# A change to a kernel

A Trainium2 kernel in Tile. Each change is traced through the code before it is run; then its result is given, and at the end why.

## The inputs

From the reference program:

~~~python
D_MODEL = 1024
BATCH = 1
SEQ = 1024
DEPTH = 1
N_BRANCH = 4
MIX_W = D_MODEL // 2
RW_N = 64
RW_H = MIX_W // RW_N
RW_RANK_W = 64
RW_RANK_A = 64
RW_RANK_G = 128
RW_GN_EPS = 64e-5
RW_COLS = 3 * MIX_W + RW_RANK_W + RW_RANK_A + RW_RANK_G
ML_H = 4
ML_DV = MIX_W // ML_H
ML_DK = ML_DV // 2
ML_CHUNK = 64
ML_COLS = 2 * ML_H * ML_DK + 2 * MIX_W + 4 * ML_H
LRU_BLOCKS = 8
LRU_BW = MIX_W // LRU_BLOCKS
LRU_CONV = 4
RG_C = 8.0
LRU_COLS = 2 * MIX_W
HG_D = 128
HG_H = MIX_W // HG_D
HG_CHUNK = 64
HG_COLS = 5 * MIX_W
D_FF = 2816
FFN_CONV = 3
NEG_BIG = -1e30
IN_SPLITS = (RW_COLS, ML_COLS, LRU_COLS, HG_COLS, N_BRANCH * D_MODEL)
N_IN = sum(IN_SPLITS)
kernel_name = "hybrid_rwkv7_mlstm_rglru_hgrn2_encoder"
_first_inputs = setup_inputs
_narrow_inputs = setup_inputs
~~~

The reference program's inputs, by name, type and shape:

~~~text
x: float32 [1, 1024, 1024]
c: float32 [1, 1024]
ada_w: float32 [1, 1024, 6144]
ada_b: float32 [1, 6144]
norm1_g: float32 [1, 1024]
w_in: float32 [1, 1024, 11024]
rw_mu: float32 [1, 1792]
rw_w0: float32 [1, 2, 512]
rw_w2: float32 [1, 2, 64, 512]
rw_a0: float32 [1, 2, 512]
rw_a2: float32 [1, 2, 64, 512]
rw_g2: float32 [1, 128, 512]
rw_kk: float32 [1, 512]
rw_ka: float32 [1, 512]
rw_rk: float32 [1, 8, 64]
rw_lnw: float32 [1, 512]
rw_lnb: float32 [1, 512]
ml_ibias: float32 [1, 2, 4]
ml_fbias: float32 [1, 2, 4]
ml_norm: float32 [1, 512]
lru_conv_w: float32 [1, 4, 512]
lru_conv_b: float32 [1, 512]
lru_wa: float32 [1, 2, 8, 64, 64]
lru_ba: float32 [1, 2, 512]
lru_wx: float32 [1, 2, 8, 64, 64]
lru_bx: float32 [1, 2, 512]
lru_lam: float32 [1, 2, 512]
hg_lb: float32 [1, 2, 512]
hg_norm: float32 [1, 512]
w_branch: float32 [1, 4, 512, 1024]
w_out: float32 [1, 1024, 1024]
norm2_g: float32 [1, 1024]
ffn_up: float32 [1, 1024, 5632]
ffn_conv_w: float32 [1, 3, 5632]
ffn_conv_b: float32 [1, 5632]
ffn_down: float32 [1, 2816, 1024]
final_g: float32 [1024]
~~~

## The kernel

This version passes the check below. Parts that the changes do not touch are left out, as marked.

~~~python
import math
from contextlib import ExitStack
from itertools import chain
import numpy as np
import concourse.bass as bass
import concourse.tile as tile
from concourse import mybir
from concourse.masks import make_identity
F32 = mybir.dt.float32
F32R = mybir.dt.float32r
U32 = mybir.dt.uint32
BF16 = mybir.dt.bfloat16
# ... lines 13 to 16 left out
P = 128
T = 1024
ADD, SUB, MUL, MAX, MIN = ALU.add, ALU.subtract, ALU.mult, ALU.max, ALU.min
class K:
# ... lines 21 to 25 left out
    def pool(self, name, bufs=1, space=None):
        if space is None:
            return self.ctx.enter_context(self.tc.tile_pool(name=name, bufs=bufs, reuse_waits="tile"))
        return self.ctx.enter_context(self.tc.tile_pool(name=name, bufs=bufs, space=space))
    def t(self, pool, shape, tag, dt=F32, **kw):
        self.n += 1
        return pool.tile(shape, dt, tag=tag, name=f"{tag}_{self.n}", **kw)
# ... lines 33 to 35 left out
    def ps(self, shape, tag=None):
        self.n += 1
        if tag is None:
            tag = self.PST[self.psturn % 2]
            self.psturn += 1
        return self.pp.tile(shape, F32, tag=tag, name=f"p{tag}_{self.n}", bufs=self.PSB[tag])
# ... lines 42 to 45 left out
        rows = self.t(wp, [P, P], f"rows{tagp}")
# ... lines 47 to 53 left out
        pt = self.ps([P, 512])
# ... lines 55 to 71 left out
        with self.tc.high_priority(offset=self.WP):
# ... lines 73 to 85 left out
    WB = {"raw": 3, "": 3, "raw_f": 1, "_f": 2}
# ... lines 87 to 102 left out
        nc.tensor.matmul(pt, lhsT=wh, rhs=uh, start=start, stop=False)
        nc.tensor.matmul(pt, lhsT=wh, rhs=ul, start=False, stop=False)
        nc.tensor.matmul(pt, lhsT=wl, rhs=uh, start=False, stop=stop)
# ... lines 106 to 110 left out
        pts = [self.ps([P, 512], tags[h]) for h in range(2)]
# ... lines 112 to 120 left out
        pt = self.ps([P, 512], self.htags[self.pturn % len(self.htags)])
# ... lines 122 to 130 left out
        src, pts, _ = pre
# ... lines 132 to 146 left out
        with self.tc.high_priority(offset=self.WP):
# ... lines 148 to 162 left out
    def split(self, src, hi, lo, hi_eng="v", lo_eng="p"):
# ... lines 164 to 182 left out
        nc.scalar.activation(e, e, AF.Exp, scale=-1.0)
        nc.scalar.activation(e, e, AF.Ln, bias=1.0)
# ... lines 185 to 293 left out
    def hg_unit(self, h, qs, fs, K2, v, o, wp):
        nc = self.nc
        NCK = T // P
# ... lines 297 to 311 left out
        def blocks(out, kt, qt):
            for c in range(NCK):
                for b in range(4):
                    t0 = c * P + 32 * b
                    mm = nc.tensor.matmul(out[32 * b:32 * b + 32, 32 * c:32 * c + 32], lhsT=kt(t0), rhs=qt(t0),
                                          start=True, stop=True, tile_position=(0, 32 * b))
            return mm
        pt = self.ps([P, 512])
# ... lines 320 to 322 left out
        for l in range(7):
            b = 1 << l
            nb = T // (2 * b)
            if l < 5:
# ... lines 327 to 333 left out
                mm = blocks(pt, lambda t: km[:, t:t + 32], lambda t: mix(Q2, t, 32, b))
                nc.vector.copy_predicated(a32, self.hgmask[:, l:l + 1, :].to_broadcast([P, NCK, 32]),
                                          pt.rearrange("p (c t) -> p c t", t=32))
            else:
                if l == 5:
                    offs = [self.ps([P, 4, P], "pc") for i in range(2)]
                for d in range(2):
                    for c in range(NCK):
                        for pr in range(P // (2 * b)):
                            base = 2 * b * pr
                            s0, t0 = (base, base + b) if d == 0 else (base + b, base)
                            mm = nc.tensor.matmul(offs[c // 4][s0:s0 + b, c % 4, t0:t0 + b],
# ... lines 346 to 350 left out
            Tn = []
            for d in range(2):
                fst, snd = (0, 1) if d == 0 else (1, 0)
# ... lines 354 to 375 left out
        for d in range(2):
# ... lines 377 to 382 left out
            st = self.t(wp, [P, NCK, P], f"hg_S{d}")
            order = list(range(NCK)) if d == 0 else list(range(NCK - 1, -1, -1))
# ... lines 385 to 406 left out
    def head_norm_T(self, o, y, wp, gcol, gate, tag, sqt="hn_sq"):
        nc = self.nc
        sq = self.t(wp, [P, 8, P], sqt)
        ss = self.t(wp, [P, 8], "hn_ss")
        nc.gpsimd.tensor_tensor(sq, o, o, op=MUL)
        nc.vector.tensor_reduce(ss, sq, axis=AX.X, op=ADD)
# ... lines 413 to 415 left out
        nc.vector.tensor_tensor(o, o, ss.unsqueeze(2).to_broadcast([P, 8, P]), op=MUL)
# ... lines 417 to 425 left out
    def ml_prep(self, ig, fg, wp, rp, dr):
        nc = self.nc
        NCK = T // P
        R = 64
# ... lines 430 to 432 left out
        nc.scalar.activation(e, e, AF.Exp, scale=-1.0)
        nc.scalar.activation(e, e, AF.Ln, bias=1.0)
# ... lines 435 to 438 left out
        gm = self.t(wp, [R, NCK], "ml_gm")
# ... lines 440 to 456 left out
        nc.vector.tensor_tensor(dec, gm, mp, op=ADD)
# ... lines 458 to 465 left out
        nc.vector.tensor_tensor(v3(w), v3(cB), gm.unsqueeze(2).to_broadcast([R, NCK, P]), op=ADD)
# ... lines 467 to 469 left out
        nc.scalar.activation(m, m, AF.Exp, scale=-1.0)
# ... lines 471 to 494 left out
    def ml_pair(self, p, qT, kT, v, hs, wp):
        nc = self.nc
        NCK = T // P
# ... lines 498 to 504 left out
        for d in range(2):
# ... lines 506 to 516 left out
            st = self.t(wp, [P, NCK, 129], f"ml_S{d}")
            order = list(range(NCK)) if d == 0 else list(range(NCK - 1, -1, -1))
            nc.gpsimd.memset(st[:, order[0], :], 0.0)
            for g in range(0, NCK - 1, 3):
                pt = self.ps([P, 512])
                cs = order[g:min(g + 3, NCK - 1)]
                for i, c in enumerate(cs):
                    for hh in range(2):
                        mm = nc.tensor.matmul(pt[64 * hh:64 * hh + 64, 129 * i:129 * i + 129],
# ... lines 526 to 533 left out
        for hh in range(2):
# ... lines 535 to 537 left out
            for d in range(2):
# ... lines 539 to 542 left out
                for c in range(NCK):
                    nc.scalar.activation(x[:, c, :], x[:, c, :], AF.Exp,
                                         bias=self.mlcol["cB"][:, c, 32 * d + h:32 * d + h + 1])
                D.append(x)
            for i in range(2):
                pt = self.ps([P, 4, P])
                for c4 in range(4):
                    sl = slice((4 * i + c4) * P, (4 * i + c4 + 1) * P)
                    mm = nc.tensor.matmul(pt[:, c4, :], lhsT=kT[r, sl], rhs=qT[r, sl], start=True, stop=True)
# ... lines 552 to 554 left out
            for d in range(2):
                num = self.t(wp, [P, NCK, 129], f"ml_num{d}")
                for g in range(0, NCK, 3):
                    n = min(3, NCK - g)
                    pt = self.ps([P, 512])
                    for i in range(n):
# ... lines 561 to 563 left out
                        mm = nc.tensor.matmul(o, lhsT=Qd[d][r, c * P:(c + 1) * P], rhs=St[d][r, c, :],
# ... lines 565 to 578 left out
    NB = 2
    def rw_params(self):
# ... lines 581 to 583 left out
        self.rw_b2 = self.t(self.cp, [P, 2, 8], "rw_b2")
        self.rw_omm = self.t(self.cp, [P, 14], "rw_omm")
        self.rw_hmu = self.t(self.cp, [P, 14], "rw_hmu")
        self.rw_sel = self.t(self.cp, [P, 4, 2], "rw_sel")
# ... lines 588 to 594 left out
        for h in range(2):
            hr = slice(64 * h, 64 * h + 64)
            nc.vector.tensor_scalar(self.rw_sel[hr, :, h], self.c("rw_rk", 0, 4)[hr], 0.5, None, op0=MUL)
    def rw_setup(self, wp):
# ... lines 599 to 604 left out
        for tl, nm in ((self.rw_mask, "k_rwm"), (self.rw_lm, "k_rwl"), (self.rw_half, "k_half")):
            nc.sync.dma_start(out=tl, in_=a[nm])
        W = P * self.NB
# ... lines 608 to 610 left out
        NC = 2 * self.NB
# ... lines 612 to 614 left out
        self.rw_turn = 0
        self.rw_M = {}
    def rw_proj(self, ct, x, wp, qb=2):
# ... lines 618 to 621 left out
        def evac(h, sl, pt):
            nc.scalar.activation(q[:, 1 + 512 * h:513 + 512 * h], pt, AF.Copy, scale=self.rw_hmu[:, ct:ct + 1])
            nc.scalar.activation(x[:, sl], pt, AF.Copy, scale=self.rw_omm[:, ct:ct + 1])
# ... lines 625 to 631 left out
    def rw_project(self, wp, extra):
        nc, a = self.nc, self.a
        NT = T // P
# ... lines 635 to 638 left out
        x = nc.scalar.activation(lor[0:64], lor[0:64], AF.Tanh)
# ... lines 640 to 642 left out
        for j in range(4):
# ... lines 644 to 652 left out
            for h in range(2):
                sl = slice(512 * h, 512 * h + 512)
# ... lines 655 to 658 left out
            for h in range(4):
                sl = slice(256 * h, 256 * h + 256)
# ... lines 661 to 672 left out
    def rw_v(self, j, wp):
        nc = self.nc
        NT = T // P
# ... lines 676 to 678 left out
        for i in range(2):
            pt = self.ps([P, 4, P], ("pc", "py")[i])
            for c in range(4):
                nc.tensor.transpose(pt[:, c, :], v[:, (4 * i + c) * P:(4 * i + c + 1) * P], self.ident)
            nc.scalar.copy(vt[:, 4 * i:4 * i + 4, :], pt)
        nc.scalar.dma_start(out=self.dV[:, :, P * j:P * j + P].rearrange("n p c -> p n c"), in_=vt)
    paturn = 0
    def pat(self):
        self.paturn += 1
        return ("pa", "pt")[self.paturn % 2]
    def rw_lin_split(self, lor, wp):
# ... lines 690 to 696 stand in the diff
            nc.scalar.dma_start(out=self.dLx[x, r, :], in_=hi[r].bitcast(F32))
            nc.scalar.dma_start(out=self.dLx[x, hs[1 - x], :], in_=lo[r].bitcast(F32))
        for x, nm in enumerate(("rw_w2", "rw_a2")):
            raw = tl("th%d" % x, F32).rearrange("p (d c) -> p d c", d=2)
            for r in hs:
# ... lines 702 to 714 stand in the diff
        W = P * NB
        if j == 0:
            self.lx = self.t(wp, [P, 2, 2, W], "rw_lx", dt=F32R)
            for d in range(2):
# ... lines 719 to 739 stand in the diff
        W = P * NB
        sl = slice(P * n0, P * n0 + W)
        rkk = self.t(wp, [P, 3, W], "rw_in", bufs=2)
        nc.sync.dma_start(out=rkk, in_=self.dIn[j, :, :, sl])
        r, k, kk = rkk[:, 0, :], rkk[:, 1, :], rkk[:, 2, :]
        sw, av = lin
        nc.gpsimd.tensor_scalar(sw, sw, 0.5, 0.5, op0=MUL, op1=ADD)
        cum = self.t(wp, [P, W], "rw_tmp", bufs=3)
        rv = slice(None) if d == 0 else slice(None, None, -1)
        nc.vector.tensor_tensor_scan(cum[:, rv], self.rw_rst, sw[:, rv], 0.0, op0=MUL, op1=ADD)
        G = sw
        nc.scalar.activation(G, cum, AF.Exp, scale=-CW)
        iG = cum
        nc.scalar.activation(iG, cum, AF.Exp, scale=CW)
# ... lines 754 to 760 stand in the diff
        hrs = [slice(0, 64), slice(64, P)]
        for h, hr in enumerate(hrs):
            nc.vector.tensor_tensor(ar[hr, :, 0, h, a0], cs(kk)[hr, :, a0], cs(G)[hr, :, a1], op=MUL)
            nc.gpsimd.tensor_copy(out=ar[hr, :, 0, h, c0], in_=cs(kk)[hr, :, c0])
            nc.vector.tensor_tensor(ar[hr, :, 1, h, :], cs(r)[hr], cs(G)[hr], op=MUL)
        nc.gpsimd.tensor_copy(out=gc, in_=cs(G)[:, :, g0])
        b = self.t(wp, [P, W], "rw_tmp", bufs=3)
        nc.vector.scalar_tensor_tensor(b, av, 1.0, kk, op0=ADD, op1=MUL)
        for h, hr in enumerate(hrs):
            nc.vector.scalar_tensor_tensor(bk[hr, :, h, :], cs(b)[hr], -0.5, cs(iG)[hr], op0=MUL, op1=MUL)
        nc.gpsimd.tensor_scalar(av, av, self.rw_kah[:, j:j + 1], self.rw_omka[:, j:j + 1], op0=MUL, op1=ADD)
        nc.gpsimd.tensor_tensor(av, av, k, op=MUL)
# ... lines 773 to 812 stand in the diff
        NC = 2 * NB
        for nm in ("uv", "mv"):
            x = b[nm] = self.t(wp, [P, 2, NC, 2, 64], "rw_" + nm, bufs=2)
            for d in range(2):
                for h in range(2):
                    hc = P * j + 64 * h
                    nc.sync.dma_start(out=x[64 - 64 * h:P - 64 * h, d, :, h, :],
                                      in_=self.dV[n0[d]:n0[d] + NB, :, hc:hc + 64].rearrange("n (e t) v -> t (n e) v", e=2))
        btm = b["btm"] = self.t(wp, [P, 2, NC, P], "rw_btm", bufs=2)
        for d in range(2):
            bk = b["bk"][d]
            pt = self.ps([P, NC, P], self.pat())
            for c in range(NC):
                nc.tensor.transpose(pt[:, c, :], bk[:, c, :, :], self.ident)
            nc.scalar.copy(btm[:, d], pt)
    def rw_solve(self, b, wp):
        nc = self.nc
        NC = 2 * self.NB
        cb = b["cb"]
        rs = lambda q: slice(32 * q, 32 * q + 32)
        c16 = self.t(wp, [P, 2 * NC, 16], "rw_c16")
        for q in range(4):
            src = cb[rs(q)].rearrange("p d c t -> p (d c) t")
            o = 32 * (q % 2)
            nc.scalar.activation(c16[rs(q)], src[:, :, o:o + 16], AF.Copy, scale=self.rw_half[rs(q), 0:1])
            nc.vector.scalar_tensor_tensor(c16[rs(q)], src[:, :, o + 16:o + 32], self.rw_half[rs(q), 1:2],
                                           c16[rs(q)], op0=MUL, op1=ADD)
        turn = b["i"] % 2
        self.dq.dma_start(out=self.dA[turn].rearrange("(g u) (s t) -> (u s) g t", u=8, t=16), in_=c16)
        SB = self.t(wp, [64, 272], "rw_SB")
        pr = self.t(wp, [64, 256], "rw_pr")
        S1 = pr[:, :256].rearrange("p (s t) -> p s t", t=16)
        nc.sync.dma_start(out=SB[0:32, :256], in_=self.dA[turn, 0:32])
        nc.sync.dma_start(out=S1[32:64].rearrange("p s t -> p (s t)"), in_=self.dA[turn, 32:64])
        nc.scalar.copy(SB[32:64, :256].rearrange("p (s t) -> p s t", t=16), S1[32:64].rearrange("p s t -> p t s"))
        ST = self.rw_ST
        def view(x, w, o, n):
            return x.rearrange("p (x w) -> p x w", w=w)[:, :, o:o + 16 * n].rearrange("p x (i c) -> p x i c",
                                                                                     c=16)[:, :, :, :n]
        G = self.t(wp, [64, 64], "rw_G")
        nc.vector.tensor_copy(out=view(ST, 34, 1, 1), in_=view(SB, 34, 1, 1))
        for n in (2, 4, 8):
            x = 8 // n
            bij, tii, tjj, xij = [view(y, 34 * n, o, n) for y, o in ((SB, n), (ST, 0), (ST, 17 * n), (ST, n))]
            g3 = G[:, :x * n * n].rearrange("p (x i j) -> p x i j", x=x, i=n)
            m = min(n, 4)
            p4 = pr[:, :x * m * n * n].rearrange("p (x i j k) -> p x i j k", x=x, i=m, j=n)
            for l, r, o in ((bij, tjj, g3), (tii, g3, xij)):
                for i in range(0, n, m):
                    for y in range(x):
                        nc.vector.tensor_tensor(p4[:, y], l[:, y, i:i + m].unsqueeze(2).to_broadcast([64, m, n, n]),
                                                r[:, y].rearrange("p k j -> p j k").unsqueeze(1).to_broadcast(
                                                    [64, m, n, n]), op=MUL)
                    nc.vector.tensor_reduce(o[:, :, i:i + m], p4, axis=AX.X, op=ADD)
        self.dq.dma_start(out=self.dT[turn], in_=ST[:, :256])
        T16 = b["T16"] = self.t(wp, [P, 2 * NC, 16], "rw_T16")
        nc.sync.dma_start(out=T16, in_=self.dT[turn].rearrange("(g u) (s t) -> (u s) g t", u=8, t=16))
    def rw_second(self, b, wp):
        nc = self.nc
        NB = self.NB
        NC = 2 * NB
        cb = b["cb"]
        fl = lambda x: x.rearrange("p d m t -> p (d m t)")
        rs = lambda q: slice(32 * q, 32 * q + 32)
        blk = lambda q, d, m, sb: cb[rs(q), d, m, 32 * sb:32 * sb + 32]
        R = self.t(wp, [P, 2, NC, 32], "rw_R")
        RT = self.t(wp, [P, 2, NC, 32], "rw_RT")
        E = self.t(wp, [P, 2, NC, 32], "rw_E")
        T16 = b["T16"].rearrange("p (d m) t -> p d m t", d=2)
        nc.scalar.activation(R[:, :, :, 0:16], T16, AF.Copy, scale=self.rw_half[:, 0:1])
        nc.vector.tensor_scalar(R[:, :, :, 16:32], T16, self.rw_half[:, 1:2], None, op0=MUL)
        nc.vector.transpose(fl(RT), fl(R))
        dm = [(d, m) for d in range(2) for m in range(NC)]
# ... lines 886 to 929 stand in the diff
        M = self.rw_M
        if j not in M:
            M[j] = self.t(wp, [P, 2, 2, 64], f"rw_M{j}")
            nc.gpsimd.memset(M[j], 0.0)
# ... lines 934 to 993 stand in the diff
                src = ysb[hr, d] if d == 0 else ysb[hr, d, ::-1, :]
                hc = P * j + 64 * h
# ... lines 996 to 1004 stand in the diff
        lnw, lnb, g2 = [self.t(wp, [P, 512], f"ro_{i}") for i in range(3)]
        nc.sync.dma_start(out=lnw, in_=a["rw_lnw"].to_broadcast([P, 512]))
        nc.sync.dma_start(out=lnb, in_=a["rw_lnb"].to_broadcast([P, 512]))
        nc.sync.dma_start(out=g2, in_=a["rw_g2"][0])
        sg = self.t(wp, [P, T], "ro_sg")
        nc.sync.dma_start(out=sg, in_=self.dSG)
        coef = self.t(wp, [P, NT, 8], "ro_coef")
        nc.vector.tensor_tensor(coef, self.rw_coef[:, 0], self.rw_coef[:, 1], op=ADD)
        h8 = lambda x: x.rearrange("p (h v) -> p h v", v=64)
        bc = lambda x: x.unsqueeze(2).to_broadcast([P, 8, 64])
        for n in range(NT):
# ... lines 1016 to 1036 left out
            pg = self.ps([P, 512], "pc")
            nc.tensor.matmul(pg, lhsT=sg[:, P * n:P * n + P], rhs=g2, start=True, stop=True)
            nc.vector.tensor_tensor(y, y, pg, op=MUL)
            pt = self.ps([P, 4, P], "pc")
# ... lines 1041 to 1043 left out
            nc.scalar.copy(yT, pt)
            nc.scalar.dma_start(out=dY[:, P * n:P * n + P].rearrange("(j p) t -> p j t", p=P), in_=yT)
    def gates(self, dG, i0, i1):
        nc = self.nc
        c0 = 1792 + 1552 + 1024 + 2560
        nxt = self.wsplit(self.win(c0 + P * i0), 8)
        for i in range(i0, i1):
            w = nxt
            pts = [self.ps([P, 512], "big") for h in range(2)]
            for k in range(8):
                if k == 1 and i + 1 < i1:
                    nxt = self.wsplit(self.win(c0 + P * (i + 1)), 8)
                for h in range(2):
                    sl = slice(512 * h, 512 * h + 512)
                    self.mm3(pts[h], w[k][0], w[k][1], self.uh[k][:, sl], self.ul[k][:, sl], k == 0, k == 7)
                if k < 7:
                    yield
            for h in range(2):
                sl = slice(512 * h, 512 * h + 512)
                g = self.t(self.wpool, [P, 512], "gt", bufs=2)
                nc.scalar.activation(g, pts[h], AF.Tanh, scale=0.5)
                nc.scalar.dma_start(out=dG[i][:, sl], in_=g)
            yield
    def proj_gen(self, src, evac):
        w = self.wsplit(src, 8)
        pts = [self.ps([P, 512], "big") for h in range(2)]
        for k in range(8):
            for h in range(2):
                sl = slice(512 * h, 512 * h + 512)
                self.mm3(pts[h], w[k][0], w[k][1], self.uh[k][:, sl], self.ul[k][:, sl], k == 0, k == 7)
            if k < 7:
                yield
        for h in range(2):
            evac(h, slice(512 * h, 512 * h + 512), pts[h])
        yield
    def tail_fill(self, gen, n):
        with self.tc.issue_after(self.last_mm0.ins):
            for _ in range(n):
                next(gen, None)
        with self.tc.issue_after(self.last_mm.ins):
            for _ in gen:
                pass
    def fill(self, mm, n=1):
        self.credit += n * self.rate
        while self.credit >= 1:
            self.credit -= 1
            with self.tc.issue_after(mm.ins):
                next(self.filler, None)
    def rwkv(self, dr, dG, es, extra):
        nc = self.nc
# ... lines 1094 to 1100 stand in the diff
        self.dV = self.t(dr, [NT, P, 512], "dV")
        self.dYr = self.t(dr, [2, NT, P, 512], "dYr")
        self.dSG = self.t(dr, [P, T], "dSG")
        self.rw_coef = self.t(self.cp, [P, 2, NT, 8], "rw_coef")
        lp = es.enter_context(self.tc.tile_pool(name="rwl", bufs=1, reuse_waits="tile"))
        self.rw_setup(lp)
        vp = es.enter_context(self.tc.tile_pool(name="rwv", bufs=1, reuse_waits="tile"))
        with self.tc.tile_pool(name="rwp", bufs=1, reuse_waits="tile") as wp:
            self.rw_project(wp, extra)
            for j in range(self.VA):
                self.rw_v(j, vp)
# ... lines 1112 to 1150 stand in the diff
    N2P = (1, 3)
    TP = (1, 3)
    SL = (1, 3)
    SP = (3,)
    SR = 6
    ADK = 6
    ADK0 = 5
    AP = 0
    def ada(self, g0, g1, wp, G=4, bufs=2, ks=8, pend=None):
        nc = self.nc
        n = 128 * G
        for g in range(g0, g1, G):
            w = self.t(wp, [P, 8, n], "ada_w", bufs=bufs)
            nc.sync.dma_start(out=w, in_=self.a["ada_w"][0, :, P * g:P * g + n].rearrange("(k p) c -> p k c", p=P))
            nb = 1 if pend is None else 4
# ... lines 1166 to 1170 left out
            if ks < 8:
                acc = self.t(wp, [P, n], "ada_acc1", bufs=nb)
                for k in range(ks, 8):
                    x = acc if k == ks else w[:, k, :]
                    if pend is None:
                        nc.gpsimd.tensor_scalar(x, w[:, k, :], self.sc[:, k:k + 1], 1.0, op0=MUL, op1=MUL)
                    else:
                        nc.scalar.activation(x, w[:, k, :], AF.Copy, scale=self.sc[:, k:k + 1])
                    if k > ks:
                        nc.gpsimd.tensor_tensor(acc, acc, x, op=ADD)
                accs.append(acc)
            if pend is None:
                self.ada_end([(g, accs)], "pa", G)
            else:
                pend.append((g, accs))
    def ada_end(self, pend, tag, G):
        nc = self.nc
        pt = self.ps([P, 512], tag)
        for i, (g, accs) in enumerate(pend):
            for x in range(G):
                for q, acc in enumerate(accs):
                    nc.tensor.matmul(pt[:, G * i + x:G * i + x + 1], lhsT=acc[:, P * x:P * x + P], rhs=self.ones,
                                     start=(q == 0), stop=(q == len(accs) - 1))
        for i, (g, _) in enumerate(pend):
            nc.vector.tensor_tensor(self.mod[:, g:g + G], pt[:, G * i:G * i + G], self.c("ada_b", g, G), op=ADD)
    def norm1_load(self, wp):
        NT = T // P
# ... lines 1198 to 1200 left out
    def norm1_stats(self, wp):
        nc = self.nc
        x = self.n1x
        for n in range(T // P):
            ss = self.t(wp, [P, 1], "n1_ss", bufs=2)
            sq = self.t(wp, [P, T], "n1_sq")
            nc.scalar.activation(sq, x[n], AF.Square, accum_out=ss)
            nc.vector.tensor_scalar(ss, ss, 1.0 / T, 1e-6, op0=MUL, op1=ADD)
            nc.scalar.activation(ss, ss, AF.Sqrt)
            nc.vector.reciprocal(ss, ss)
            nc.vector.tensor_scalar(x[n], x[n], ss, None, op0=MUL)
    def norm1(self, wp, ks):
# ... lines 1213 to 1215 left out
        for k in ks:
            u = self.t(wp, [P, T], "n1_u", bufs=2)
            for i in range(2):
                pt = self.ps([P, 512], ("ps", "pt")[i])
# ... lines 1220 to 1224 left out
                else:
                    nc.scalar.activation(u[:, sl], pt, AF.Identity, scale=self.g1[:, k:k + 1],
                                         bias=self.mod[:, k:k + 1])
# ... lines 1228 to 1236 left out
    def run(self):
        nc, a, tc = self.nc, self.a, self.tc
        NT = T // P
        self.up = self.pool("up")
        self.wpool = self.pool("wpool")
        dr = self.ctx.enter_context(tc.tile_pool(name="dr", bufs=1, space=bass.MemoryType.DRAM))
# ... lines 1243 to 1252 left out
        with ExitStack() as es:
            wp = es.enter_context(tc.tile_pool(name="st", bufs=1, reuse_waits="tile"))
# ... lines 1255 to 1287 left out
        with tc.tile_pool(name="rwo", bufs=1, side="right", reuse_waits="tile") as wp:
            self.rw_post(dY[0], wp)
        ml = ExitStack()
        vp = ml.enter_context(tc.tile_pool(name="mlv", bufs=1, side="right", reuse_waits="tile"))
        mv = self.t(vp, [P, NT, 4, 129], "ml_v")
# ... lines 1293 to 1298 left out
                pt = self.ps([P, 4, P], "ps")
# ... lines 1300 to 1342 left out
        with ml as es:
# ... lines 1344 to 1350 left out
            with ExitStack() as e2:
# ... lines 1352 to 1355 left out
                bias = self.t(wp, [P, 1], "ml_b")
# ... lines 1357 to 1376 left out
            hs, q, kk = {}, {}, {}
# ... lines 1378 to 1461 left out
        wp = es.enter_context(tc.tile_pool(name="wo", bufs=1, reuse_waits="tile"))
        rs = [None] * 2
# ... lines 1464 to 1469 left out
        def w_out(i):
            sl = HS[i]
            ss = self.t(wp, [P, 512], "n2_ss", bufs=2)
            for k in range(8):
                pt = self.ps([P, 512], "pc")
# ... lines 1475 to 1497 left out
            pt = self.ps([P, 512], "ps")
# ... lines 1499 to 1505 left out
            r = self.ps([P, 512], "pt")
# ... lines 1507 to 1528 left out
        wp = es.enter_context(tc.tile_pool(name="ffu", bufs=1, reuse_waits="tile"))
# ... lines 1530 to 1544 left out
        def t_sums():
            for k in range(4):
# ... lines 1547 to 1560 left out
                lx = [self.t(fp, [P, T], "hT", dt=F32R, bufs=10) for _ in range(2)]
# ... lines 1562 to 1644 left out
        s1 = strassen(1)
# ... lines 1646 to 1662 left out
        wp = self.pool("ff")
# ... lines 1664 to 1699 left out
            pt = [self.ps([P, 512], t) for t in (("pc", "ps"), ("pa", "py"))[n % 2]]
# ... lines 1701 to 1723 left out
        pt = self.ps([P, 512])
# ... lines 1725 to 1736 left out
        tl, sqs = [], []
# ... lines 1738 to 1743 left out
                      (7, [self.ps([P, 512], "pc"), self.ps([P, 512], "pc")], self.ps([P, 512], "ps"))]
# ... lines 1745 to 1752 left out
        for i, (n, pt, ss) in enumerate(tl):
# ... lines 1754 to 1820 left out
~~~

## The check

Each version is built for the chip and then run in the instruction-level simulator with its race detector on. The run must end, and the outputs must be finite and agree with the reference within bounds. A version can fail by a data race, a semaphore race, a deadlock, NaN or inf, wrong values, a read of memory that it has not written, or a refusal by the build. The simulator fills memory that was never written with NaN and refuses most reads of bytes that still belong to an earlier tile. Tile gives a tile its slot at its first write; tiles of one tag take their slots in the order in which the code first writes them, while other ready work may be reordered; a deadlock over slots is found when the kernel is built. The race detector takes semaphore waits and drains, with what follows from them, as order. Queue order serves between TensorE's matmuls and transposes, except in the row-tile case below; on another engine it does not order a compute instruction's write after an earlier compute instruction's read, whatever the distance. It also counts as data races, when nothing orders them, two engines on one PSUM bank and 32-partition quadrant, reads included; two matmuls from different row tiles of one tiling mode into one bank and quadrant; and two Pool instructions in which different Q7 cores both read or both write the same 16 partitions, the cores being counted from each operand's start partition. A wait on an engine's compute instruction covers its earlier compute instructions. Most reads of SBUF or PSUM bytes last written under another tensor's name are refused, padding included.

## Change 1, to the kernel above

~~~diff
--- before.py
+++ after.py
@@ -690,7 +690,7 @@
         nc, a = self.nc, self.a
         hs = (slice(0, 64), slice(64, P))
         tl = lambda tag, dt=F32R: self.t(wp, [P, T], "lru_" + tag, dt=dt)
-        hi, lo, wl = tl("s00"), tl("s01"), tl("s10").rearrange("p (d c) -> p d c", d=2)
+        hi, lo = tl("s00"), tl("s01")
         nc.scalar.copy(hi, lor)
         nc.vector.tensor_tensor(lo, lor, hi.bitcast(F32), op=SUB)
         for x, r in enumerate(hs):
@@ -702,13 +702,13 @@
                 nc.sync.dma_start(out=raw[r], in_=a[nm][0].rearrange("d i c -> i d c"))
             w = tl("a2%d" % x).rearrange("p (d c) -> p d c", d=2)
             nc.vector.tensor_copy(out=w, in_=raw)
+            wl = tl("s1%d" % x).rearrange("p (d c) -> p d c", d=2)
+            nc.gpsimd.memset(wl[hs[1 - x]].bitcast(F32), 0.0)
             nc.gpsimd.tensor_tensor(wl[hs[x]], raw[hs[x]], w[hs[x]].bitcast(F32), op=SUB)
             for d in range(2):
-                nc.sync.dma_start(out=self.dLw[:, :, 2 * x + d, :].rearrange("j p c -> p j c"),
-                                  in_=w[:, d].rearrange("p (j c) -> p j c", c=P).bitcast(F32))
-        for d in range(2):
-            nc.sync.dma_start(out=self.dLw[:, :, 4 + d, :].rearrange("j p c -> p j c"),
-                              in_=wl[:, d].rearrange("p (j c) -> p j c", c=P).bitcast(F32))
+                for y, t in ((0, w), (4, wl)):
+                    nc.sync.dma_start(out=self.dLw[:, :, y + 2 * x + d, :].rearrange("j p c -> p j c"),
+                                      in_=t[:, d].rearrange("p (j c) -> p j c", c=P).bitcast(F32))
     def rw_lin(self, j, bt, wp):
         nc = self.nc
         NB = self.NB
@@ -719,21 +719,23 @@
                 n0 = bt * NB if d == 0 else T // P - NB - bt * NB
                 nc.sync.dma_start(out=self.lx[:, d].bitcast(F32),
                                   in_=self.dLx[:, :, P * n0:P * n0 + W].rearrange("x p t -> p x t"))
-        lw = self.t(wp, [P, 6, P], "rw_lw", dt=F32R)
+        lw = self.t(wp, [P, 8, P], "rw_lw", dt=F32R)
         nc.sync.dma_start(out=lw.bitcast(F32), in_=self.dLw[j])
         out = []
         for d in range(2):
             lin = []
-            for x, rows in enumerate((slice(0, 64), slice(64, P))):
+            pt = self.ps([P, 2, W], self.pat())
+            for x in range(2):
+                for y in range(2):
+                    nc.tensor.matmul(pt[:, x, :], lhsT=lw[:, 4 * y + 2 * x + d, :], rhs=self.lx[:, d, x, :],
+                                     start=(y == 0), stop=(y == 1))
+            for x in range(2):
                 o = self.t(wp, [P, W], f"rw_l{x}", bufs=3)
-                pt = self.ps([P, W], self.pat())
-                nc.tensor.matmul(pt, lhsT=lw[:, 2 * x + d, :], rhs=self.lx[:, d, x, :], start=True, stop=False)
-                nc.tensor.matmul(pt, lhsT=lw[rows, 4 + d, :], rhs=self.lx[rows, d, x, :], start=False, stop=True)
-                nc.scalar.activation(o, pt, AF.Tanh, scale=0.5, bias=self.rw_b2[:, x, 4 * d + j:4 * d + j + 1])
+                nc.scalar.activation(o, pt[:, x, :], AF.Tanh, scale=0.5, bias=self.rw_b2[:, x, 4 * d + j:4 * d + j + 1])
                 lin.append(o)
             out.append(lin)
         return out
-    def rw_dir(self, j, d, n0, lin, wp):
+    def rw_dir(self, j, d, n0, lin, gc, wp):
         nc = self.nc
         CW = math.exp(-0.5)
         NB = self.NB
@@ -754,7 +756,6 @@
         ar = self.t(wp, [P, 2 * NB, 2, 2, 64], "rw_AR", bufs=6)
         NC = 2 * NB
         bk = self.t(wp, [P, NC, 2, 64], "rw_BK", bufs=2)
-        gc = self.t(wp, [P, NC], "rw_gc", bufs=6)
         cs = lambda x: x.rearrange("p (c s) -> p c s", s=64)
         a0, a1, c0, g0 = ((slice(1, 64), slice(0, 63), slice(0, 1), 63) if d == 0 else
                           (slice(0, 63), slice(1, 64), slice(63, 64), 0))
@@ -773,40 +774,44 @@
         for h, hr in enumerate(hrs):
             (nc.gpsimd if h < self.BKP else nc.vector).tensor_tensor(bk[hr, :, 1 - h, :], cs(av)[hr], cs(iG)[hr], op=MUL)
         nc.gpsimd.tensor_tensor(av, r, av, op=MUL)
-        return ar, bk, gc, av
+        return ar, bk, av
     def rw_first(self, j, bt, lin, wp):
         nc = self.nc
         NT, NB = T // P, self.NB
         NC = 2 * NB
         n0 = [bt * NB, NT - NB - bt * NB]
         cb = self.t(wp, [P, 2, NC, P], "rw_cb", bufs=3)
-        ops = []
+        gc = self.t(wp, [P, 2, NC], "rw_gc", bufs=3)
+        ops = [self.rw_dir(j, d, n0[d], lin[d], gc[:, d], wp) for d in range(2)]
+        b = dict(j=j, bt=bt, n0=n0, ar=[o[0] for o in ops], bk=[o[1] for o in ops], gc=gc, cb=cb, i=self.rw_turn)
+        self.rw_turn += 1
+        yield b
         for d in range(2):
-            ops.append(self.rw_dir(j, d, n0[d], lin[d], wp))
-        for d in range(2):
-            ar, bk, _, _ = ops[d]
-            for h in range(2):
-                hr, ho = slice(64 * h, 64 * h + 64), slice(64 - 64 * h, P - 64 * h)
-                pt = self.ps([P, NC, P], self.pat())
-                for c in range(NC):
-                    nc.tensor.matmul(pt[:, c, :], lhsT=bk[hr, c, :, :], rhs=ar[hr, c, :, h, :], start=True, stop=True)
+            ar, bk, _ = ops[d]
+            hrs = [(slice(64 * h, 64 * h + 64), slice(64 - 64 * h, P - 64 * h)) for h in range(2)]
+            pts = [self.ps([P, NC, P], self.pat()) for h in range(2)]
+            for c in range(NC):
+                for h, (hr, _) in enumerate(hrs):
+                    nc.tensor.matmul(pts[h][:, c, :], lhsT=bk[hr, c, :, :], rhs=ar[hr, c, :, h, :], start=True, stop=True)
+            for h, (hr, ho) in enumerate(hrs):
+                pt = pts[h]
                 for o, rows, x in ((cb[hr, d], hr, pt[hr]),
                                    (ar[ho, :, :, h, :], ho, pt[ho].rearrange("p c (x t) -> p c x t", x=2))):
                     m = self.rw_mask[rows, d]
                     if len(o.shape) == 4:
                         m = m.rearrange("p (x t) -> p x t", x=2)
                     nc.vector.tensor_tensor(o, x, m.unsqueeze(1).to_broadcast(list(o.shape)), op=MUL)
-        b = dict(j=j, bt=bt, n0=n0, ar=[o[0] for o in ops], gc=[o[2] for o in ops], cb=cb, i=self.rw_turn)
-        self.rw_turn += 1
-        self.rw_solve(b, wp)
+            if d == 1:
+                self.rw_solve(b, wp)
+            yield
+        pt = self.ps([P, 2, NB, 2], self.pat())
         for d in range(2):
-            pt = self.ps([P, NB, 2], self.pat())
             for n in range(NB):
-                nc.tensor.matmul(pt[:, n, :], lhsT=ops[d][3][:, P * n:P * n + P], rhs=self.rw_sel[:, j, :],
+                nc.tensor.matmul(pt[:, d, n, :], lhsT=ops[d][2][:, P * n:P * n + P], rhs=self.rw_sel[:, j, :],
                                  start=True, stop=True)
-            nc.scalar.copy(self.rw_coef[:, d, n0[d]:n0[d] + NB, 2 * j:2 * j + 2], pt)
-        b["bk"] = [o[1] for o in ops]
-        return b
+        for d in range(2):
+            nc.scalar.copy(self.rw_coef[:, d, n0[d]:n0[d] + NB, 2 * j:2 * j + 2], pt[:, d])
+        yield
     def rw_btm(self, b, wp):
         nc = self.nc
         NB, j, n0 = self.NB, b["j"], b["n0"]
@@ -886,44 +891,40 @@
         pe = self.ps([P, 2, NC, 32], "ps")
         for d, m in dm:
             for q in range(4):
-                mm = nc.tensor.matmul(pe[rs(q), d, m, :], lhsT=blk(q, d, m, q % 2), rhs=(RT, R)[d][rs(q), d, m, :],
-                                      start=True, stop=True, tile_position=(32 * q, 32 * q))
-        self.fill(mm, 2)
+                nc.tensor.matmul(pe[rs(q), d, m, :], lhsT=blk(q, d, m, q % 2), rhs=(RT, R)[d][rs(q), d, m, :],
+                                 start=True, stop=True, tile_position=(32 * q, 32 * q))
         nc.vector.tensor_tensor(E, pe, self.rw_lm.unsqueeze(2).to_broadcast([P, 2, NC, 32]), op=MUL)
+        yield
         pe = self.ps([P, 2, NC, 32], "ps")
         for d, m in dm:
             for q in range(4):
-                mm = nc.tensor.matmul(pe[rs(q), d, m, :], lhsT=E[rs(q), d, m, :], rhs=(R, RT)[d][rs(q), d, m, :],
-                                      start=True, stop=True, tile_position=(32 * q, 32 * q))
-        self.fill(mm, 2)
+                nc.tensor.matmul(pe[rs(q), d, m, :], lhsT=E[rs(q), d, m, :], rhs=(R, RT)[d][rs(q), d, m, :],
+                                 start=True, stop=True, tile_position=(32 * q, 32 * q))
         TT, Tn = R, RT
         for d in range(2):
             nc.vector.tensor_tensor(TT[:, d], (R, RT)[d][:, d], pe[:, d], op=ADD)
         nc.vector.transpose(fl(Tn), fl(TT))
+        yield
         TF = b["TF"] = self.rw_TFt[b["i"] % 2]
-        qq = lambda d: [((2 * hf, 2 * hf + 1) if d == 0 else (2 * hf + 1, 2 * hf)) for hf in range(2)]
-        pe = self.ps([P, 2, NC, 32], "ps")
-        for d in range(2):
-            for hf, (q0, q1) in enumerate(qq(d)):
-                for m in range(NC):
-                    mm = nc.tensor.matmul(pe[rs(q1), d, m, :], lhsT=blk(q0, d, m, q1 % 2), rhs=Tn[rs(q0), d, m, :],
-                                          start=True, stop=True, tile_position=(32 * q0, 32 * q1))
-        self.fill(mm)
-        for d in range(2):
-            for hf, (q0, q1) in enumerate(qq(d)):
-                nc.vector.tensor_copy(out=E[rs(q1), d], in_=pe[rs(q1), d])
-        pe = self.ps([P, 2, NC, 32], "ps")
-        for d in range(2):
-            for hf, (q0, q1) in enumerate(qq(d)):
-                for m in range(NC):
-                    mm = nc.tensor.matmul(pe[rs(q0), d, m, :], lhsT=E[rs(q1), d, m, :], rhs=TT[rs(q1), d, m, :],
-                                          start=True, stop=True, tile_position=(32 * q1, 32 * q0))
-        self.fill(mm)
-        for d in range(2):
-            for hf, (q0, q1) in enumerate(qq(d)):
-                nc.vector.tensor_copy(out=TF[rs(q0), d, :, 32 * (q1 % 2):32 * (q1 % 2) + 32], in_=pe[rs(q0), d])
+        qq = [(d, 2 * hf + d, 2 * hf + 1 - d) for d in range(2) for hf in range(2)]
+        pe = self.ps([P, NC, 32], "ps")
+        for m in range(NC):
+            for d, q0, q1 in qq:
+                nc.tensor.matmul(pe[rs(q1), m, :], lhsT=blk(q0, d, m, q1 % 2), rhs=Tn[rs(q0), d, m, :],
+                                 start=True, stop=True, tile_position=(32 * q0, 32 * q1))
+        E3 = self.t(wp, [P, NC, 32], "rw_E3")
+        nc.vector.tensor_copy(out=E3, in_=pe)
+        yield
+        pe = self.ps([P, NC, 32], "ps")
+        for m in range(NC):
+            for d, q0, q1 in qq:
+                nc.tensor.matmul(pe[rs(q0), m, :], lhsT=E3[rs(q1), m, :], rhs=TT[rs(q1), d, m, :],
+                                 start=True, stop=True, tile_position=(32 * q1, 32 * q0))
+        for d, q0, q1 in qq:
+            nc.vector.tensor_copy(out=TF[rs(q0), d, :, 32 * (q1 % 2):32 * (q1 % 2) + 32], in_=pe[rs(q0)])
         for q in range(4):
             nc.scalar.copy(TF[rs(q), :, :, 32 * (q % 2):32 * (q % 2) + 32], TT[rs(q)])
+        yield
     def rw_chain(self, b, wp):
         nc = self.nc
         NB, j = self.NB, b["j"]
@@ -934,60 +935,79 @@
         NC = 2 * NB
         ysb = self.t(wp, [P, 2, NC, 64], "rw_ysb")
         halves = [(h, slice(64 * h, 64 * h + 64), slice(64 - 64 * h, P - 64 * h)) for h in range(2)]
-        for st in range(NC):
-            if st % 2 == 0:
-                py = self.ps([P, 2, 2, 64], "py")
+        prio = lambda: self.tc.high_priority(offset=self.HP)
+        def both(x, st, h, rows):
+            v = x[rows, 0, st, h, :]
+            w = x[rows, 1, NC - 1 - st, h, :]
+            return bass.AP(v.tensor, v.offset, [list(v.ap[0]), [w.offset - v.offset, 2], [1, 64]])
+        def y(st, part):
             cs = (st, NC - 1 - st)
-            ss = []
-            for d, c in enumerate(cs):
-                ar, mv = b["ar"][d], b["mv"][:, d, c]
-                if st == 0:
-                    for h, hr, _ in halves:
-                        nc.gpsimd.tensor_copy(out=mv[hr, h, :], in_=M[j][hr, d, h, :])
-                pt = self.ps([P, 64], "pc")
-                for h, hr, ho in halves:
-                    mm = nc.tensor.matmul(pt[hr, :], lhsT=ar[:, c, 0, h, :], rhs=mv[:, h, :], start=True, stop=True,
-                                          tile_position=(0, 64 * h))
-                s = self.t(wp, [P, 64], f"rw_s{d}", bufs=2)
-                if self.SE == 0:
-                    nc.scalar.copy(s, pt)
-                else:
-                    nc.vector.tensor_copy(out=s, in_=pt)
-                ss.append(s)
-            self.fill(mm, self.CF[0])
-            for d, c in enumerate(cs):
-                uv = b["uv"][:, d, c]
-                pu = self.ps([P, 64], "pc")
+            if st % 2 == 0 and part == 0:
+                self.rw_py = self.ps([P, 2, 2, 64], "py")
+            py = self.rw_py
+            def y2(d, start):
                 for h, hr, _ in halves:
-                    mm = nc.tensor.matmul(pu[hr, :], lhsT=b["TF"][hr, d, c, :], rhs=ss[d][hr, :], start=True, stop=True,
-                                          tile_position=(64 * h, 64 * h))
+                    nc.tensor.matmul(py[hr, st % 2, d, :], lhsT=b["cb"][hr, d, cs[d], 64:P], rhs=b["uv"][hr, d, cs[d], h, :],
+                                     start=start, stop=not start, tile_position=(64 * h, 64 * h))
+            def y1(d, start):
                 for h, hr, _ in halves:
-                    if self.UE[h] == 0:
-                        nc.scalar.copy(uv[hr, h, :], pu[hr, :])
-                    else:
-                        nc.vector.tensor_copy(out=uv[hr, h, :], in_=pu[hr, :])
-            self.fill(mm, self.CF[1])
-            for d, c in enumerate(cs):
-                gc, ar, uv, mv = b["gc"][d], b["ar"][d], b["uv"][:, d, c], b["mv"][:, d, c]
-                mo = M[j][:, d] if st == NC - 1 else b["mv"][:, d, cs[d] + 1 - 2 * d]
-                gm = self.t(wp, [P, 64], f"rw_gm{d}", bufs=2)
-                for h, hr, _ in halves:
-                    nc.gpsimd.tensor_scalar(gm[hr, :], mv[hr, h, :], gc[hr, c:c + 1], 1.0, op0=MUL, op1=MUL)
-                pm = self.ps([P, 64], "pc")
-                for h, hr, _ in halves:
-                    mm = nc.tensor.matmul(pm[hr, :], lhsT=b["btm"][:, d, c, hr], rhs=uv[:, h, :], start=True, stop=True,
-                                          tile_position=(0, 64 * h))
-                for h, hr, _ in halves:
-                    nc.vector.scalar_tensor_tensor(mo[hr, h, :], pm[hr, :], gc[hr, c:c + 1], gm[hr, :], op0=MUL, op1=ADD)
-                for h, hr, _ in halves:
-                    nc.tensor.matmul(py[hr, st % 2, d, :], lhsT=ar[:, c, 1, h, :], rhs=mv[:, h, :], start=True, stop=False,
-                                     tile_position=(0, 64 * h))
-                for h, hr, _ in halves:
-                    nc.tensor.matmul(py[hr, st % 2, d, :], lhsT=b["cb"][hr, d, c, 64:P], rhs=uv[hr, h, :], start=False,
-                                     stop=True, tile_position=(64 * h, 64 * h))
-            self.fill(mm, self.CF[2])
+                    nc.tensor.matmul(py[hr, st % 2, d, :], lhsT=b["ar"][d][:, cs[d], 1, h, :], rhs=b["mv"][:, d, cs[d], h, :],
+                                     start=start, stop=not start, tile_position=(0, 64 * h))
+            if part == 0:
+                y2(0, True)
+                y1(0, False)
+                y1(1, True)
+                return
+            y2(1, False)
             if st % 2 == 1:
                 nc.scalar.copy(ysb[:, :, st - 1:st + 1, :].rearrange("p d s v -> p s d v"), py)
+        for h, hr, _ in halves:
+            for d, c in enumerate((0, NC - 1)):
+                nc.gpsimd.tensor_copy(out=b["mv"][hr, d, c, h, :], in_=M[j][hr, d, h, :])
+        for st in range(NC):
+            cs = (st, NC - 1 - st)
+            with prio():
+                pt = self.ps([P, 2, 64], "pc")
+                for d, c in enumerate(cs):
+                    for h, hr, _ in halves:
+                        nc.tensor.matmul(pt[hr, d, :], lhsT=b["ar"][d][:, c, 0, h, :], rhs=b["mv"][:, d, c, h, :],
+                                         start=True, stop=True, tile_position=(0, 64 * h))
+                s = self.t(wp, [P, 2, 64], "rw_s", bufs=2)
+                nc.scalar.copy(s, pt)
+            yield
+            with prio():
+                pu = self.ps([P, 2, 64], "pc")
+                for d, c in enumerate(cs):
+                    for h, hr, _ in halves:
+                        nc.tensor.matmul(pu[hr, d, :], lhsT=b["TF"][hr, d, c, :], rhs=s[hr, d, :], start=True, stop=True,
+                                         tile_position=(64 * h, 64 * h))
+                for h, hr, _ in halves:
+                    nc.scalar.copy(both(b["uv"], st, h, hr), pu[hr])
+                gm = []
+                for d, c in enumerate(cs):
+                    x = self.t(wp, [P, 64], f"rw_gm{d}", bufs=2)
+                    for h, hr, _ in halves:
+                        nc.gpsimd.tensor_scalar(x[hr, :], b["mv"][hr, d, c, h, :], b["gc"][hr, d, c:c + 1], 1.0, op0=MUL, op1=MUL)
+                    gm.append(x)
+            if st:
+                y(st - 1, 0)
+            with prio():
+                pm = self.ps([P, 2, 64], "pc")
+                for d, c in enumerate(cs):
+                    for h, hr, _ in halves:
+                        nc.tensor.matmul(pm[hr, d, :], lhsT=b["btm"][:, d, c, hr], rhs=b["uv"][:, d, c, h, :], start=True,
+                                         stop=True, tile_position=(0, 64 * h))
+                for d, c in enumerate(cs):
+                    mo = M[j][:, d] if st == NC - 1 else b["mv"][:, d, cs[d] + 1 - 2 * d]
+                    for h, hr, _ in halves:
+                        nc.vector.scalar_tensor_tensor(mo[hr, h, :], pm[hr, d, :], b["gc"][hr, d, c:c + 1], gm[d][hr, :],
+                                                       op0=MUL, op1=ADD)
+            if st:
+                y(st - 1, 1)
+            if st == NC - 1:
+                y(st, 0)
+                y(st, 1)
+            yield
         for d in range(2):
             n0 = b["n0"][d]
             for h, hr, _ in halves:
@@ -996,9 +1016,6 @@
                 nc.scalar.dma_start(out=self.dYr[d, n0:n0 + NB, :, hc:hc + 64].rearrange("n (e t) v -> t (n e) v", e=2),
                                     in_=src)
     BKP = 0
-    SE = 0
-    UE = (0, 0)
-    CF = (1, 0, 1)
     def rw_post(self, dY, wp):
         nc, a = self.nc, self.a
         NT = T // P
@@ -1094,7 +1111,7 @@
         NT = T // P
         self.dIn = self.t(dr, [4, P, 3, T], "dIn")
         self.dLx = self.t(dr, [2, P, T], "dLx")
-        self.dLw = self.t(dr, [4, P, 6, P], "dLw")
+        self.dLw = self.t(dr, [4, P, 8, P], "dLw")
         self.dA = self.t(dr, [2, 64, 256], "dA")
         self.dT = self.t(dr, [2, 64, 256], "dT")
         self.dq = nc.sync
@@ -1112,39 +1129,62 @@
         self.ptags = [("big", "big")]
         wp = es.enter_context(self.tc.tile_pool(name="rw", bufs=1, reuse_waits="tile"))
         order = [(j, bt) for bt in range(NT // self.NB) for j in range(4)]
-        prev = None
+        n = len(order)
         self.WP, self.wact = self.WP2, self.WA
         self.filler = self.gates(dG, 0, self.NG)
-        self.rate, self.credit = (8 * self.NG - self.GATE0 - self.GATE1) / (float(self.NFILL) * len(order)), 0.0
-        for _ in range(self.GATE1):
-            next(self.filler)
+        left = 8 * self.NG - self.GATE0 - self.GATE1 - 2 * self.ENDF
+        rate, credit = (left / float(n) - 4) / 4, 0.0
+        def pieces(k):
+            for _ in range(k):
+                next(self.filler, None)
+        pieces(self.GATE1)
         lin = self.rw_lin(*order[0], wp)
-        cur = self.rw_first(*order[0], lin, wp)
+        gen = self.rw_first(*order[0], lin, wp)
+        cur = next(gen)
+        for _ in gen:
+            pass
+        lin = self.rw_lin(*order[1], wp)
         for j in range(self.VA, 4):
             self.rw_v(j, vp)
-        for _ in range(self.GATE0):
-            next(self.filler)
-        for g in range(len(order) + 1):
-            if g + 1 < len(order):
-                lin = self.rw_lin(*order[g + 1], wp)
-            if cur is not None:
-                self.rw_btm(cur, wp)
-            if prev is not None:
-                with self.tc.high_priority(offset=self.HP):
-                    self.rw_chain(prev, wp)
-            if cur is not None:
-                self.rw_second(cur, wp)
-            nxt = self.rw_first(*order[g + 1], lin, wp) if g + 1 < len(order) else None
-            prev, cur = cur, nxt
-        for _ in self.filler:
-            pass
+        prev = None
+        with self.tc.manual_schedule(engines={mybir.EngineType.PE}):
+            for g in range(n + 1):
+                chn = self.rw_chain(prev, wp) if prev is not None else iter(())
+                sec = self.rw_second(cur, wp) if cur is not None else iter(())
+                fst, nxt = iter(()), None
+                for st in range(4):
+                    next(chn, None)
+                    if prev is not None:
+                        pieces(1)
+                    next(chn, None)
+                    next(sec, None)
+                    if st == 0 and cur is not None:
+                        self.rw_btm(cur, wp)
+                    if st == 0 and g + 1 < n:
+                        fst = self.rw_first(*order[g + 1], lin, wp)
+                        nxt = next(fst)
+                    elif st:
+                        next(fst, None)
+                    if st == 3 and g + 2 < n:
+                        lin = self.rw_lin(*order[g + 2], wp)
+                    if prev is None:
+                        pieces(self.GATE0 // 4)
+                    else:
+                        credit += rate if g < n else rate + self.ENDF / 2
+                        k = int(credit + 1e-6)
+                        credit -= k
+                        pieces(k)
+                next(chn, None)
+                prev, cur = cur, nxt
+            for _ in self.filler:
+                pass
         self.WP, self.wact = 300, False
     HP = 300
     GATE0 = 8
     GATE1 = 8
     VA = 2
     NG = 28
-    NFILL = 14
+    ENDF = 4
     WP2 = 2000
     WA = True
     GR = 4
~~~

### Trace

1. Inventory of the diff, in order.
   - `rw_lin_split`: one shared `wl` becomes one per x, tags `lru_s10`/`lru_s11`, with a Pool memset of the other 64 rows. DRAM `dLw` goes to 8 planes.
   - `rw_lin`: `lw` is [P,8,P]; both x share a PSUM tile [P,2,256].
   - `rw_dir`: `gc` is passed in.
   - `rw_first`: becomes a generator; h=0/1 matmuls interleave over two tiles; coef shares one tile.
   - `rw_second`: becomes a generator; the off-diagonal `pe` is [P,NC,32]; new `rw_E3`.
   - `rw_chain`: becomes a generator; d is merged into the `pc` tiles; `both` is a hand-built AP; y matmuls are delayed and reordered.
   - `rwkv`: new loop under `manual_schedule` for PE; `rate`/`credit` are local.

2. Split weights. For x=0, `wl[64:128]` is zeroed and `wl[0:64]` gets raw-w; x=1 is the mirror. All 128 rows are written before the DMAs. Planes `y + 2*x + d` cover 0..7 once each, and the reader uses `4*y + 2*x + d`. The second matmul formerly read only `rows`. It now adds zero times the finite lo part in the other rows, so the sum is unchanged. The two Pool writes are on disjoint partitions. Whether `lru_s11` already exists is not printed.

3. `rw_lin` PSUM. 2*256 fp32 = 2048 bytes, exactly one bank. Within x the order is start at y=0, then accumulate at y=1, before x=1 starts. The x=1 start clears bits for the bank, not data, and group x=0 is finished. Closed by `start=(y == 0), stop=(y == 1)` inside the x loop.

4. Row tiles in `rw_first`. Does interleaving h put row tiles 0 and 64 into one bank and quadrant? `pts` takes two consecutive `pat()` calls, which return `pa` and `pt` in some order, so the two h values are always on different banks. For d=1 each tag is reused only after its DVE mask reads. The odd coef call flips parity for the next group, and the same release wait stands there.

5. `rw_second`, third product. `qq` = (0,0,1),(0,2,3),(1,1,0),(1,3,2). Outputs go to quadrants 1,3,0,2 from row tiles 0,2,1,3. Each quadrant gets one row tile, though d is no longer a column index. All four quadrants are written, so the full copy to `E3` reads no unwritten word. Fourth product: outputs in 0,2,1,3 from row tiles 1,3,0,2, again one each. `E3[rs(q1)]` holds the (d,q1) block that its `TT[rs(q1), d]` partner needs. The TF columns are 32:64 for d=0 and 0:32 for d=1, the same as before.

6. Generator counts. `rw_second` has four yields and is called at st 0..3, so the last TF copy is traced at st=3. `rw_chain` has 2*4=8 yields, called twice per st; the extra `next(chn, None)` after the loop emits the `dYr` DMAs. `rw_first` yields b, then d=0, d=1 with solve, then coef: st 0,1,2,3. So `T16` is set at st=2 of iteration g and read at st=0 of g+1. `uv`/`mv`/`btm` are made at st=0 of g, and the chain uses them at g+1.

7. Slots, since PE now follows trace order: does any first write need a slot whose last user is traced later?
   - `rw_BK` bufs=2: the new pair is written after `rw_btm(cur)`, in the same st=0.
   - `rw_AR` bufs=6, `rw_cb` and `rw_gc` bufs=3: iteration g writes group g+1 over group g-2, whose chain ended in iteration g-1.
   - `rw_uv`, `rw_mv`, `rw_btm` bufs=2: group g over g-2, the same.
   - `rw_T16` bufs=1: rewritten at st=2, after its readers at st=0.
   - `rw_l1` bufs=3: `rw_lin(g+2)` at st=3 follows `next(fst)`, which emitted the coef matmuls on `av`.
   - `rw_ysb` bufs=1: the previous chain's DMAs precede it.
   - `rw_TFt[i % 2]`: written at st=3 of g, while chain g-1 reads the other one.
   
   Each closes in trace order. The gates' weights keep their own internal order, one generation ahead; the `wsplit` body is left out.

8. Chain PSUM. `pt` and `pm` use tile (0,64h); `pu` uses (64h,64h). With both d in one bank, every quadrant still sees a single row tile. Each group there is a single matmul, so repeated `start=True` does no harm.

9. The y accumulation. Part 0 issues y2(0,start), y1(0,add), y1(1,start); part 1 issues y2(1,add). Does a start hit the py bank between y1(1) and y2(1)? Only the `pm` matmuls come between, on tag `pc`. PE order is held by `manual_schedule`. Odd steps: y(1,0) clears bits for st%2=0 columns that y(0,1) already completed. For h=1, y2 has K=64 at row 64 and y1 has K=128 at row 0: different tiling modes, so the rule on row tiles of one mode does not match. For the last trip st=3: y(2,0), pm, y(2,1), y(3,0), y(3,1), copy. Each py is copied after its odd part 1, and a new one is taken at part 0 of an even step.

10. `both`. The uv row is 2*4*2*64=1024 elements. The step is 512+(3-2st)*128: 896 at st=0, 640 at st=1, 128 at st=3. It stays positive and inside the row, with dim 0 the partition step. That meets the Trainium skill's SBUF rule that partitions come from dim 0 alone. The shape [64,2,64] equals `pu[hr]`. The tensor handle is kept, so accesses still belong to the tile; how the tracker treats it is not printed.

11. First reads in `mv`. Rows ho come by DMA; rows hr at c=0 (d=0) and c=3 (d=1) come from the Pool copies of M, the rest from `mo` at c+1 or c-1. `gm` reads only those written. For `uv`, rows hr are copied before y2 and pm read them. `M[j]` full memset then half copy on Pool: with operand starts 0 and 64 different cores are involved, a read after write that the Trainium skill says needs a semaphore; Tile tracks it as a dependency on the M tile.

12. Gate pieces. 28*8=224 in all. Used: 8 before the loop, 4*2=8 at g=0, 16*12.5=200, plus 4*2=8 more at g=16. That is 224, and the drain loop catches any rounding rest.

13. Leftovers. `self.rate`/`self.credit` are no longer set here, while `fill` still uses them; later setters lie in omitted lines. SBUF growth: `lw` +1 KiB, `E3` +0.5 KiB, possibly `lru_s11` 4 KiB; the total cannot be formed.

14. Weighing. No printed line gives a certain fault. The riskiest accesses are the split py accumulation, closed by the PE order and the single start per d, and the merged `pe`, closed by the disjoint quadrants of `qq`. What remains is unseen: later use of `rate`, space, and how the fixed PE order meets the weight slots. The forecast is that the version will pass.

Verdict before the run: it passes the check (chance of passing: 77 in 100).

### Result

The version passed the check. It also gave the right result on a Trainium2 chip.

## Why change 1 passed

A near version deadlocked:

~~~text
DeadlockException: Deadlock detected!
Tile rw_lx_787_4369 (needed by I-4370, InstDMACopy from kernel.py::720) is waiting for a slot of tag 'rw_lx' of pool 'rw' (bufs=1); all of that tag's slots are held by rw_lx_511_2583.
Tile rw_mv_774_4254 (needed by I-4425, InstTensorCopy from kernel.py::960) is waiting for a slot of tag 'rw_mv' of pool 'rw' (bufs=2); all of that tag's slots are held by rw_mv_611_3193, rw_mv_684_3685.
Tile rw_in_642_3379 (needed by I-3380, InstDMACopy from kernel.py::745) is waiting for a slot of tag 'rw_in' of pool 'rw' (bufs=2); all of that tag's slots are held by rw_in_580_2973, rw_in_585_2998.
[cut]
~~~

From that version to this one (the hunks that bear on the fault; 2 others are left out):

~~~diff
--- before.py
+++ after.py
@@ -941,17 +941,23 @@
             w = x[rows, 1, NC - 1 - st, h, :]
             return bass.AP(v.tensor, v.offset, [list(v.ap[0]), [w.offset - v.offset, 2], [1, 64]])
-        def y(st):
+        def y(st, part):
             cs = (st, NC - 1 - st)
-            if st % 2 == 0:
+            if st % 2 == 0 and part == 0:
                 self.rw_py = self.ps([P, 2, 2, 64], "py")
             py = self.rw_py
-            for d, c in enumerate(cs):
+            def y2(d, start):
                 for h, hr, _ in halves:
-                    nc.tensor.matmul(py[hr, st % 2, d, :], lhsT=b["cb"][hr, d, c, 64:P], rhs=b["uv"][hr, d, c, h, :],
-                                     start=True, stop=False, tile_position=(64 * h, 64 * h))
-            for d, c in enumerate(cs):
+                    nc.tensor.matmul(py[hr, st % 2, d, :], lhsT=b["cb"][hr, d, cs[d], 64:P], rhs=b["uv"][hr, d, cs[d], h, :],
+                                     start=start, stop=not start, tile_position=(64 * h, 64 * h))
+            def y1(d, start):
                 for h, hr, _ in halves:
-                    nc.tensor.matmul(py[hr, st % 2, d, :], lhsT=b["ar"][d][:, c, 1, h, :], rhs=b["mv"][:, d, c, h, :],
-                                     start=False, stop=True, tile_position=(0, 64 * h))
+                    nc.tensor.matmul(py[hr, st % 2, d, :], lhsT=b["ar"][d][:, cs[d], 1, h, :], rhs=b["mv"][:, d, cs[d], h, :],
+                                     start=start, stop=not start, tile_position=(0, 64 * h))
+            if part == 0:
+                y2(0, True)
+                y1(0, False)
+                y1(1, True)
+                return
+            y2(1, False)
             if st % 2 == 1:
                 nc.scalar.copy(ysb[:, :, st - 1:st + 1, :].rearrange("p d s v -> p s d v"), py)
@@ -1150,4 +1159,6 @@
                     next(chn, None)
                     next(sec, None)
+                    if st == 0 and cur is not None:
+                        self.rw_btm(cur, wp)
                     if st == 0 and g + 1 < n:
                         fst = self.rw_first(*order[g + 1], lin, wp)
@@ -1155,6 +1166,4 @@
                     elif st:
                         next(fst, None)
-                    if st == 2 and cur is not None:
-                        self.rw_btm(cur, wp)
                     if st == 3 and g + 2 < n:
                         lin = self.rw_lin(*order[g + 2], wp)
~~~

The build could most easily break on tag `rw_BK`, bufs=2. Both slots hold the current group's pair until the transposes in `rw_btm` read them. The first `next(fst)` runs `rw_dir`, whose writes of the new pair need those slots.

In the near version `rw_btm` stood under `st == 2`. Under `manual_schedule` the PE instructions then came as the `rw_first` matmuls on the new pair (st=1), and the transposes of the old pair (st=2). The matmuls wait for the new pair, that pair waits for the old slots, and those wait for transposes queued behind the matmuls.

Here `if st == 0 and cur is not None: self.rw_btm(cur, wp)` comes ahead of `rw_first`. The rule comes from the code and Tile's slot handling. The message names `rw_lx`, `rw_mv` and `rw_in`, likely downstream waits; the printed part does not show `rw_BK`.

The near `y` had a second fault, not run: y2 for d=1 with `start=True` cleared the bits of d=0 in the same bank and quadrants, so the d=0 y1 would overwrite y2's part. That is the PSUM page's rule. The passing order y2(0), y1(0), y1(1), y2(1) does not have it.

The trace in hindsight. Step 7 decided it: "the new pair is written after `rw_btm(cur)`, in the same st=0" is exactly what the near version lacked. Step 9 closed the start and accumulate order within a bank. Recounted: the `both` step is 896 at st=0 and 128 at st=3; the gate pieces are 8+8+200+8=224; `lw` grows by 1024 bytes and `E3` takes 512. Step 14 ranked the y accumulation and merged `pe` as riskiest and left out `rw_BK`. Step 13's "later setters lie in omitted lines" was a guess, and the weight slots rested on the unprinted `wsplit` body. The pass settles the doubts on space, those slots, `rate` and the tracking of `both`; the chip result was right too.

To carry over. When a change fixes one engine's order with `manual_schedule`, check for each tag that the old tile's last reader on that engine is traced before that engine's first instruction that depends on the new tile. When accumulation groups share a PSUM bank and quadrant, finish one before the next group's start.
